# A change to a kernel

A Trainium2 kernel in Tile. Each change is traced through the code before it is run; then its result is given, and at the end why.

## The inputs

From the reference program:

~~~python
D_MODEL = 1024
BATCH = 1
SEQ = 1024
DEPTH = 1
DEC_BATCH = 1
DEC_SEQ = 2048
PAST_LEN = 128
D_MIX = D_MODEL
D_SSM = D_MIX // 2
D_ATTN = D_MIX - D_SSM
SSM_GROUP = 16
N_SSM_GROUPS = D_SSM // SSM_GROUP
SSM_STATE = 64
HEAD_DIM = 64
N_HEADS = D_ATTN // HEAD_DIM
N_KV_HEADS = 2
GQA_GROUP = N_HEADS // N_KV_HEADS
WINDOW = 128
BLOCK = 128
N_BUCKETS = 32
MAX_DISTANCE = 128
RMS_EPS = 1e-6
NEG_INF = -1e30
STEP_MIN = 0.001
STEP_MAX = 0.1
D_IN_PROJ = 2 * D_SSM + D_ATTN + 2 * N_KV_HEADS * HEAD_DIM + D_ATTN
SPLITS = (D_SSM, 2 * D_SSM, 2 * D_SSM + D_ATTN,
          2 * D_SSM + D_ATTN + N_KV_HEADS * HEAD_DIM,
          2 * D_SSM + D_ATTN + 2 * N_KV_HEADS * HEAD_DIM)
kernel_name = "hymba_s5_window_gqa_encoder"
_first_inputs = setup_inputs
_narrow_inputs = setup_inputs
~~~

The reference program's inputs, by name, type and shape:

~~~text
x_prompt: float32 [1, 1024, 1024]
x_sample: float32 [1, 2048, 1024]
norm_w: float32 [1, 1024]
w_in: float32 [1, 1024, 2304]
lam_re: float32 [1, 2, 32, 64]
lam_im: float32 [1, 2, 32, 64]
log_step: float32 [1, 2, 32]
b_re: float32 [1, 2, 32, 64, 16]
b_im: float32 [1, 2, 32, 64, 16]
c_re: float32 [1, 2, 32, 16, 64]
c_im: float32 [1, 2, 32, 16, 64]
d_skip: float32 [1, 32, 16]
w_glu: float32 [1, 512, 512]
b_glu: float32 [1, 512]
ssm_norm_w: float32 [1, 512]
sink: float32 [1, 8]
attn_norm_w: float32 [1, 512]
w_out: float32 [1, 1024, 1024]
rel_bias: float32 [32, 8]
final_norm_w: float32 [1024]
~~~

## The kernel

This version passes the check below. Parts that the changes do not touch are left out, as marked.

~~~python
import math
from contextlib import ExitStack
import numpy as np
import concourse.bass as bass
import concourse.tile as tile
from concourse import mybir
from concourse._compat import with_exitstack
F32 = mybir.dt.float32
F32R = mybir.dt.float32r
BF16 = mybir.dt.bfloat16
I32 = mybir.dt.int32
AF = mybir.ActivationFunctionType
ALU = mybir.AluOpType
PSUM = bass.MemoryType.PSUM
DRAM = bass.MemoryType.DRAM
P = 128
SEQS = (1024, 2048)
NTOK = sum(SEQS)
DM = 1024
KM = DM // P
HALF = 512
NH = 8
HD = 64
NG = 32
NDG = 64
GH = 16
T = 8
UNIT = 1024
NU = NTOK // UNIT
UC = UNIT // T
CH = 256
NBLK = NTOK // P
EPS = 1e-6
NEG = -1e30
COL_U, COL_Z, COL_Q, COL_V = 0, 512, 1024, 1664
QK = 640
VZ = 640
def f32(t):
    return t.bitcast(F32)
# ... lines 40 to 42 left out
def hymba_layer_kernel(ctx, tc, x, xt, w_in, nw, lre, lim, lstep, bre, bim, cre, cim, dsk, w_glu, bglu,
                       snw, anw, sink, w_out, relb, fnw, ident_d, flip_d, onehot, out):
    nc = tc.nc
    V, A, G, TE = nc.vector, nc.scalar, nc.gpsimd, nc.tensor
    def pool(name, bufs=1, side=None, space=None):
        kw = {"reuse_waits": "tile"}
        if space is DRAM:
            kw = {}
        if space is not None:
            kw["space"] = space
        if side is not None:
            kw["side"] = side
        return tc.tile_pool(name=name, bufs=bufs, **kw)
    def load(dst, src):
        nc.sync.dma_start(out=dst, in_=src)
    def store(dst, src):
# ... lines 59 to 71 stand in the diff
    csc = dp.tile([P, NDG, P], F32, name="csc")
    msc = dp.tile([P, NG, P], F32, name="msc")
    bvsc = dp.tile([NH, 512], F32, name="bvsc")
    ident = cp.tile([P, P], F32, name="ident")
    load(ident, ident_d)
    nw_sb = cp.tile([P, KM], F32, name="nw_sb")
    load(nw_sb, nw)
    nwq_sb = cp.tile([P, KM], F32, name="nwq_sb")
    V.tensor_scalar_mul(nwq_sb, nw_sb, 0.125)
    ones = cp.tile([P, 1], F32, name="ones")
    V.memset(ones, 1.0)
    ssq = cp.tile([P, NBLK], F32, name="ssq")
    rstd = cp.tile([P, NBLK], F32, name="rstd")
    ssq_s = cp.tile([P, NBLK], F32, name="ssq_s")
    rs_s = cp.tile([P, NBLK], F32, name="rs_s")
    sq_s = cp.tile([P, NBLK], F32, name="sq_s")
# ... lines 88 to 92 left out
    nsgn = cp.tile([P, 1], F32, name="nsgn")
    V.memset(nsgn[0:64], 1.0)
    V.memset(nsgn[64:128], -1.0)
    rsp = ctx.enter_context(pool("rsp", bufs=2))
    def rsqrt(eng, dst, src, n, scale, sq=None):
        v = rsp.tile([P, n], F32, tag=f"rv{n}", name="rv")
        eng.tensor_scalar(out=v, in0=src, scalar1=scale, scalar2=EPS, op0=ALU.mult, op1=ALU.add)
        yi = rsp.tile([P, n], I32, tag=f"ry{n}", name="ry")
        eng.tensor_scalar(out=yi, in0=v.bitcast(I32), scalar1=-0.5, scalar2=1597463007.0,
# ... lines 102 to 127 stand in the diff
        TE.matmul(ps, lhsT=wh, rhs=xl, start=False, stop=False)
        TE.matmul(ps, lhsT=wl, rhs=xh, start=False, stop=last)
    def ssm_prep(prep, prep2, pps):
        cnt = [0]
        def sm(n=NDG, dt=F32, p=prep2):
            cnt[0] += 1
            return p.tile([P, n], dt, tag=f"s{cnt[0]}", name=f"s{cnt[0]}")
        def tt(o, a, b, op):
            V.tensor_tensor(out=o, in0=a, in1=b, op=op)
        def ts(o, a, s1, op0, s2=None, op1=None):
            if op1 is None:
# ... lines 139 to 142 left out
        for h in range(2):
            load(lr[64 * h:64 * h + 64], lre)
            load(li[64 * h:64 * h + 64], lim)
        load(dt, lstep.partition_broadcast(P) if len(lstep.shape) == 1 else
             bass.AP(tensor=lstep.tensor, offset=lstep.offset, ap=[[0, P], [1, NDG]]))
        MAGIC = 12582912.0
        def exp_(o, xin):
            xc, n, r, p, h, e1, e2 = sm(), sm(), sm(), sm(), sm(), sm(dt=I32), sm(dt=I32)
            ts(xc, xin, -174.0, ALU.max, 174.0, ALU.min)
            ts(n, xc, 1.4426950408889634, ALU.mult, MAGIC, ALU.add)
# ... lines 153 to 168 left out
        mag, th = sm(), sm()
# ... lines 170 to 178 left out
        for cc in (c1, c2, c3):
# ... lines 180 to 182 left out
        A.activation(out=sn, in_=th, func=AF.Sin)
# ... lines 184 to 186 left out
        A.activation(out=cs, in_=kk, func=AF.Sin)
# ... lines 188 to 193 left out
        nr, den, q1, q2, cr, ci, cis = sm(), sm(), sm(), sm(), sm(), sm(), sm()
# ... lines 195 to 198 left out
        V.reciprocal(out=den, in_=den)
# ... lines 200 to 219 left out
        V.tensor_copy(out=a_r, in_=pr[:, T])
# ... lines 221 to 226 left out
        G.tensor_copy(out=pbr[:, :, bw], in_=pr[:, :, bw])
# ... lines 228 to 256 left out
        NB = 8
        for dg0 in range(0, NDG, NB):
            slot = 1 if dg0 < NG else 0
            st = prep2.tile([P, NB, T, GH], F32, tag="bst", name="bst", bufs=2)
            s2 = prep2.tile([P, NB, T, GH], F32, tag="bst2", name="bst2", bufs=1)
            eng = V if dg0 % (4 * NB) else G
# ... lines 263 to 266 left out
                ps = pps.tile([P, 4, P], F32, tag="pp", name="pstr")
# ... lines 268 to 273 left out
    def ssm_prep_c(prep, prep3, pps, xb, pcr, pci):
# ... lines 275 to 283 left out
        V.tensor_tensor(out=dd, in0=ident[0:GH, 0:GH].unsqueeze(1).to_broadcast([GH, NG, GH]),
                        in1=ds_sb.unsqueeze(2).to_broadcast([GH, NG, GH]), op=ALU.mult)
        NB = 4
        W = T * GH
        for g0 in range(0, NG, NB):
            sts = []
            for d in range(2):
                st = prep3.tile([P, NB, T + 1, GH], F32, tag=f"cst{d}", name=f"cst{d}", bufs=2)
                s2 = prep3.tile([P, NB, T + 1, GH], F32, tag=f"cs2{d}", name=f"cs2{d}", bufs=1)
                eng = V if (g0 // NB) % 2 == 0 or d == 0 else G
                dg0 = d * NG + g0
                bp = lambda t: view(t, dg0, [[1, NB], [NDG, T + 1], [0, GH]])
                bx = lambda t: view(t, dg0 * GH, [[GH, NB], [0, T + 1], [1, GH]])
                eng.tensor_tensor(out=st, in0=bx(c1), in1=bp(pcr), op=ALU.mult)
                eng.tensor_tensor(out=s2, in0=bx(c2), in1=bp(pci), op=ALU.mult)
                eng.tensor_tensor(out=st, in0=st, in1=s2, op=ALU.add)
                o = 1 if d == 0 else 0
                store(csc[:, dg0:dg0 + NB], st[:, :, o:o + T].rearrange("p g t h -> p g (t h)"))
                sts.append(st)
            e = prep3.tile([GH, NB, 15 * GH], F32, tag="e", name="e", bufs=2)
            ps = [pps.tile([P, 4, P], F32, tag="pp", name=f"psk{d}") for d in range(2)]
            for i in range(NB):
                for d in range(2):
                    o = 0 if d == 0 else 1
                    TE.matmul(ps[d][0:GH, i], lhsT=xb[:, d * NG + g0 + i],
                              rhs=sts[d][:, i, o:o + T].rearrange("p t h -> p (t h)"), start=True, stop=True)
            V.tensor_tensor(out=e[:, :, W - GH:W], in0=ps[0][0:GH, :, 0:GH], in1=dd[:, g0:g0 + NB], op=ALU.add)
            V.tensor_tensor(out=e[:, :, W - GH:W], in0=ps[1][0:GH, :, W - GH:W], in1=e[:, :, W - GH:W], op=ALU.add)
            A.copy(out=e[:, :, W:], in_=ps[0][0:GH, :, GH:])
            A.copy(out=e[:, :, 0:W - GH], in_=ps[1][0:GH, :, 0:W - GH])
            for j in range(T):
                store(msc[GH * j:GH * j + GH, g0:g0 + NB], e[:, :, (T - 1 - j) * GH:(T - 1 - j) * GH + W])
# ... lines 316 to 324 stand in the diff
        V.memset(S[:, NG:NDG, nk:nk + 1], 0.0)
        NB = 4
        per = 512 // nk
        n = 0
        for g0 in range(0, NG, NB):
            u = load_u(up, units, g0, NB)
            for d in range(2):
                dg0 = d * NG + g0
# ... lines 333 to 339 stand in the diff
                    if n % 2:
                        V.tensor_copy(out=dst, in_=ps)
                    else:
                        A.copy(out=dst, in_=ps)
                    n += 1
    def scan(tp, S, nk):
        row = nk + 1
        def col(k, p0, p1):
            f = 1 + k
            b = NG * row + nk - 1 - k
            s = S[p0:p1]
            return view(s, f, [[b - f, 2], [row, NG]])
        v2 = lambda t: t.rearrange("p (d g) -> p d g", d=2)
        for k in range(1, nk):
            t1 = tp.tile([P, NDG], F32, tag="t1", name="t1", bufs=2)
            t2 = tp.tile([P, NDG], F32, tag="t2", name="t2", bufs=2)
            V.tensor_tensor(out=v2(t2[0:64]), in0=col(k - 1, 64, 128), in1=v2(a_i[64:128]), op=ALU.mult)
            V.tensor_tensor(out=v2(t2[64:128]), in0=col(k - 1, 0, 64), in1=v2(a_i[0:64]), op=ALU.mult)
            V.tensor_tensor(out=v2(t1), in0=col(k - 1, 0, P), in1=v2(a_r), op=ALU.mult)
            V.tensor_tensor(out=v2(t1), in0=v2(t1), in1=col(k, 0, P), op=ALU.add)
            V.tensor_tensor(out=col(k, 0, P), in0=v2(t1), in1=v2(t2), op=ALU.add)
    def c_map(up, pps, S, units, nk):
        NB = 4
        per = 512 // nk
        for g0 in range(0, NG, NB):
            u = load_u(up, units, g0, NB)
            m = up.tile([P, NB, P], F32, tag="m", name="m", bufs=2)
            load(m, msc[:, g0:g0 + NB])
            c = up.tile([P, 2, NB, P], F32, tag="c", name="c", bufs=2)
# ... lines 369 to 387 stand in the diff
    pps = p1.enter_context(pool("ps1", space=PSUM))
    wh = wp.tile([P, KM, 1024], F32R, name="w1h")
    wl = wp.tile([P, KM, 1024], F32R, name="w1l")
    usts = {}
    def rms_chunk(c):
        for b in (2 * c, 2 * c + 1):
            xr = wp.tile([P, DM], F32, tag="xtok", name="xtok", bufs=2)
            load(xr, x[b * P:(b + 1) * P])
            jk = wp.tile([P, DM], BF16, tag="jk", name="jk", bufs=1)
            A.activation(out=jk, in_=xr, func=AF.Square, accum_out=ssq[:, b:b + 1])
        rsqrt(G, rstd[:, 2 * c:2 * c + 2], ssq[:, 2 * c:2 * c + 2], 2, 1.0 / DM)
        ps = pps.tile([P, CH], F32, tag="pr", name="psr", bufs=1)
        for i in range(2):
            TE.matmul(ps[:, i * P:(i + 1) * P], lhsT=rstd[:, 2 * c + i:2 * c + i + 1].to_broadcast([P, P]),
                      rhs=ident, start=True, stop=True)
        rr = wp.tile([P, CH], F32, tag="rr", name="rr", bufs=2)
# ... lines 404 to 444 stand in the diff
    with pool("bm1", side=right) as up:
# ... lines 446 to 480 stand in the diff
        for ft in range(5):
            ps = pps.tile([P, CH], F32, tag="pj", name="psq", bufs=3)
            f = slice(ft * P, (ft + 1) * P)
            for k in range(KM):
                mm3(ps, qh[:, k, f], ql[:, k, f], hi[:, k], lo[:, k], k == 0, k == KM - 1)
# ... lines 486 to 493 stand in the diff
        for i in range(2):
            b = 2 * c + i
            tk = slice(i * P, (i + 1) * P)
            pv = [pps.tile([P, 320], F32, tag="pv", name="psv", bufs=4) for _ in range(2)]
            for k in range(KM):
                for xx, ww, st, sp_ in ((hi, vh, k == 0, False), (hi, vl, False, False), (lo, vh, False, k == KM - 1)):
                    for n in range(2):
                        TE.matmul(pv[n], lhsT=xx[:, k, tk], rhs=ww[:, k, n * 320:(n + 1) * 320], start=st, stop=sp_)
            vt = wp.tile([P, P], F32, tag="vt", name="vt", bufs=2)
            zt = wp.tile([P, HALF], F32, tag="zat", name="zat", bufs=2)
            rb = rstd[:, b:b + 1]
# ... lines 505 to 511 stand in the diff
    woh = p4c.tile([P, KM, DM], F32R, name="woh")
    wol = p4c.tile([P, KM, DM], F32R, name="wol")
    bias = p4c.tile([P, NH, 384], F32, name="bias")
    fn_sb = p4c.tile([P, DM], F32, name="fn_sb")
    sk = p4c.tile([P, NH], F32, name="sk")
    nsk = p4c.tile([P, NH], F32, name="nsk")
    def p4_consts(tp, pps):
        wsc = tp.tile([P, 8], F32, name="wsc")
        load(wsc[:, 0:4], snw)
        load(wsc[:, 4:8], anw)
        V.tensor_scalar_mul(wsc[:, 0:4], wsc[:, 0:4], 0.5)
        for k in range(KM):
            split_w(woh[:, k], wol[:, k], tp, w_out[k * P:(k + 1) * P], DM, wsc[:, k:k + 1])
        load(fn_sb, bass.AP(tensor=fnw.tensor, offset=fnw.offset, ap=[[0, P], [1, DM]]))
        load(sk, bass.AP(tensor=sink.tensor, offset=sink.offset, ap=[[0, P], [1, NH]]))
        V.tensor_scalar_mul(nsk, sk, -1.0)
        rb = tp.tile([33, NH], F32, name="rb")
        V.memset(rb, NEG)
        load(rb[0:32], relb)
        oh = tp.tile([33, 512], F32, name="oh")
# ... lines 532 to 538 stand in the diff
        store(bvsc, bv)
# ... lines 540 to 546 stand in the diff
        c_map(up, pps, S_s, [1, 2], 2 * UC)
    es_s.close()
    with pool("ps4", space=PSUM, bufs=2) as pps, pool("glu") as gp:
        wgh = gp.tile([P, 4, HALF], F32R, name="wgh")
        wgl = gp.tile([P, 4, HALF], F32R, name="wgl")
        for k in range(4):
            split_w(wgh[:, k], wgl[:, k], gp, w_glu[k * P:(k + 1) * P], HALF, 1.0)
        hb = gp.tile([P, 4], F32, name="hb")
        load(hb, bglu)
        V.tensor_scalar_mul(hb, hb, 0.5)
        with pool("p4ct") as tp:
            p4_consts(tp, pps)
        for un in range(NU):
# ... lines 560 to 566 stand in the diff
                glo = gp.tile([P, 4, 512], F32R, tag="glo", name="glo", bufs=2)
                cs = slice(64 * hf, 64 * hf + 64)
                gv = [gr[ft][:, :, cs].rearrange("p j c -> p c j") for ft in range(4)]
                nat = lambda t: t.rearrange("p (c j) -> p c j", j=T)
                for ft in range(4):
                    A.copy(out=nat(ghi[:, ft]), in_=gv[ft])
                    eng = G if ft % 2 else V
                    eng.tensor_tensor(out=nat(glo[:, ft]), in0=gv[ft], in1=nat(f32(ghi[:, ft])), op=ALU.subtract)
                sqs = []
                for ot in range(4):
                    ps = pps.tile([P, 512], F32, tag="pg", name="psg", bufs=3)
                    f = slice(ot * P, (ot + 1) * P)
                    for k in range(4):
                        mm3(ps, wgh[:, k, f], wgl[:, k, f], ghi[:, k], glo[:, k], k == 0, k == 3)
                    t = gp.tile([P, 512], F32, tag="gt", name="gt_", bufs=2)
                    A.activation(out=t, in_=ps, func=AF.Tanh, bias=hb[:, ot:ot + 1], scale=0.5)
                    V.scalar_tensor_tensor(out=nat(t), in0=nat(t), scalar=1.0, in1=gv[ot], op0=ALU.add, op1=ALU.mult)
                    sq = gp.tile([P, 512], F32, tag="gsq", name="gsq", bufs=5)
                    A.activation(out=sq, in_=t, func=AF.Square)
                    sqs.append(sq)
                    zt = gp.tile([P, 512], F32, tag="gz", name="gz", bufs=2)
                    load(zt, zssc[un][f, hf * 512:(hf + 1) * 512])
                    eng = V if ot % 2 else G
                    eng.tensor_tensor(out=zt, in0=t, in1=zt, op=ALU.mult)
                    store(yssc[un][f, hf * 512:(hf + 1) * 512], zt)
                pq = pps.tile([P, 4], F32, tag="pq", name="psq_", bufs=1)
                for i in range(4):
                    for ot in range(4):
                        TE.matmul(pq[:, i:i + 1], lhsT=sqs[ot][:, i * P:(i + 1) * P], rhs=ones,
                                  start=ot == 0, stop=ot == 3)
                b0 = un * 8 + hf * 4
                V.tensor_copy(out=ssq_s[:, b0:b0 + 4], in_=pq)
# ... lines 599 to 605 stand in the diff
        n = s // P
        for b in range(n):
# ... lines 608 to 613 stand in the diff
        m = (w1 - w0) * P
        tk = slice((s0 + w0) * P, (s0 + w1) * P)
        kt = p4.tile([P, 2, 2, (SB + 2) * P], F32R, tag="kt", name="kt", bufs=2)
# ... lines 617 to 736 stand in the diff
    large = 8 + sum((n >= t).astype(np.int64) for t in (12, 16, 23, 32, 46, 64, 91))
    bucket = np.where(rel > 0, 16, 0) + np.where(n < 8, n, large)
    bucket = np.where(n <= P, bucket, 32)
    return (bucket[None, :] == np.arange(33)[:, None]).astype(np.float32)
def layout(inp):
    a = {k: np.asarray(v) for k, v in inp.items()}
    x = np.concatenate([a["x_prompt"][0], a["x_sample"][0]], axis=0)
    dgp = lambda t: t[0].transpose(2, 0, 1).reshape(64, NDG)
# ... lines 745 to 755 stand in the diff
    import concourse.bacc as _bacc
    from concourse.bass_utils import run_bass_kernel_spmd as _run
    nc = _bacc.Bacc("TRN2", target_bir_lowering=False, num_devices=1)
    arrays, args = {}, []
    for i, a in enumerate(layout(inputs)):
        a = np.ascontiguousarray(a)
        arrays[f"in_{i}_dram"] = a
        args.append(nc.dram_tensor(f"in_{i}_dram", a.shape, mybir.dt.from_np(a.dtype), kind="ExternalInput").ap())
    args.append(nc.dram_tensor("out_0_dram", (NTOK, DM), F32, kind="ExternalOutput").ap())
# ... lines 765 to 769 left out
~~~

## The check

Each version is built for the chip and then run in the instruction-level simulator with its race detector on. The run must end, and the outputs must be finite and agree with the reference within bounds. A version can fail by a data race, a semaphore race, a deadlock, NaN or inf, wrong values, a read of memory that it has not written, or a refusal by the build. The simulator fills memory that was never written with NaN and refuses most reads of bytes that still belong to an earlier tile. Tile gives a tile its slot at its first write; tiles of one tag take their slots in the order in which the code first writes them, while other ready work may be reordered; a deadlock over slots is found when the kernel is built.

## Change 1, to the kernel above

~~~diff
--- before.py
+++ after.py
@@ -59,13 +59,13 @@
         nc.sync.dma_start(out=dst, in_=src)
     cp = ctx.enter_context(pool("const"))
     dp = ctx.enter_context(pool("scratch", space=DRAM))
-    usc = [dp.tile([T, NG, GH, UC], F32, name=f"usc{u}") for u in range(NU)]
-    gsc = [dp.tile([T, NG, GH, UC], F32, name=f"gsc{u}") for u in range(NU)]
+    usc = [dp.tile([T, GH, NG, UC], F32, name=f"usc{u}") for u in range(NU)]
+    gsc = [dp.tile([T, GH, NG, UC], F32, name=f"gsc{u}") for u in range(NU)]
     zssc = [dp.tile([HALF, UNIT], F32, name=f"zssc{u}") for u in range(NU)]
     yssc = [dp.tile([HALF, UNIT], F32, name=f"yssc{u}") for u in range(NU)]
     qkh = dp.tile([QK, NTOK], F32, name="qkh")
     qkl = dp.tile([QK, NTOK], F32, name="qkl")
-    vsc = dp.tile([NTOK, P], F32, name="vsc")
+    vsc = dp.tile([NTOK, 2 * P], F32, name="vsc")
     zasc = dp.tile([NTOK, HALF], F32, name="zasc")
     rrsc = dp.tile([P, NTOK], F32, name="rrsc")
     bsc = dp.tile([P, NDG, P], F32, name="bsc")
@@ -102,26 +102,35 @@
                           op0=ALU.mult, op1=ALU.add)
         y = yi.bitcast(F32)
         b = rsp.tile([P, n], F32, tag=f"rb{n}", name="rb")
-        for it in range(4):
-            eng.tensor_tensor(out=b, in0=y, in1=y, op=ALU.mult)
-            eng.tensor_tensor(out=b, in0=b, in1=v, op=ALU.mult)
+        for it in range(3):
+            if n == 1:
+                eng.tensor_scalar(out=b, in0=y, scalar1=y, scalar2=v, op0=ALU.mult, op1=ALU.mult)
+            else:
+                eng.tensor_tensor(out=b, in0=y, in1=y, op=ALU.mult)
+                eng.tensor_tensor(out=b, in0=b, in1=v, op=ALU.mult)
             eng.tensor_scalar(out=b, in0=b, scalar1=-0.5, scalar2=1.5, op0=ALU.mult, op1=ALU.add)
-            d = dst if it == 3 else y
+            d = dst if it == 2 else y
             eng.tensor_tensor(out=d, in0=y, in1=b, op=ALU.mult)
         if sq is not None:
             eng.tensor_tensor(out=sq, in0=dst, in1=v, op=ALU.mult)
-    def split_w(hi, lo, wr, src, n, scale):
-        raw = wr.tile([P, n], F32, tag="wraw", name="wraw")
+    def split_w(hi, lo, wr, src, n, scale, bufs=3):
+        raw = wr.tile([P, n], F32, tag="wraw", name="wraw", bufs=bufs)
         load(raw, src)
         A.activation(out=hi, in_=raw, func=AF.Copy, scale=scale)
         V.scalar_tensor_tensor(out=lo, in0=raw, scalar=scale, in1=f32(hi), op0=ALU.mult, op1=ALU.subtract)
-    def load_x(xp, c, raw_bufs):
-        raw = xp.tile([P, KM, CH], F32, tag="xraw", name="xraw", bufs=raw_bufs)
-        load(raw, xt[:, c * CH:(c + 1) * CH].rearrange("(k p) t -> p k t", p=P))
+    def load_x(xp, c, parts=1, mid=None):
+        raw = xp.tile([P, KM, CH], F32, tag="xraw", name="xraw", bufs=1)
         hi = xp.tile([P, KM, CH], F32R, tag="xhi", name="xhi", bufs=2)
         lo = xp.tile([P, KM, CH], F32R, tag="xlo", name="xlo", bufs=2)
-        A.activation(out=hi, in_=raw, func=AF.Copy)
-        G.tensor_tensor(out=lo, in0=raw, in1=f32(hi), op=ALU.subtract)
+        n = KM // parts
+        for i in range(parts):
+            s = slice(i * n, (i + 1) * n)
+            if mid is not None:
+                mid(i)
+            load(raw[:, s], xt[:, c * CH:(c + 1) * CH].rearrange("(k p) t -> p k t", p=P)[:, s])
+            A.activation(out=hi[:, s], in_=raw[:, s], func=AF.Copy)
+            eng = V if parts > 1 and i % 2 == 0 else G
+            eng.tensor_tensor(out=lo[:, s], in0=raw[:, s], in1=f32(hi[:, s]), op=ALU.subtract)
         return hi, lo
     def mm3(ps, wh, wl, xh, xl, first, last):
         TE.matmul(ps, lhsT=wh, rhs=xh, start=first, stop=False)
@@ -316,9 +325,7 @@
     def load_u(up, units, g0, ng):
         u = up.tile([P, ng, len(units) * UC], F32, tag="ug", name="ug", bufs=2)
         for n, un in enumerate(units):
-            for j in range(T):
-                load(u[GH * j:GH * j + GH, :, n * UC:(n + 1) * UC],
-                     usc[un][j, g0:g0 + ng].rearrange("g h c -> h g c"))
+            load(u[:, :, n * UC:(n + 1) * UC], usc[un][:, :, g0:g0 + ng].rearrange("j h g c -> (j h) g c"))
         return u
     def b_map(up, pps, S, units, nk):
         V.memset(S[:, 0:NG, 0:1], 0.0)
@@ -333,7 +340,7 @@
                 bm = up.tile([P, NB, P], F32, tag="bm", name="bm", bufs=3)
                 load(bm, bsc[:, dg0:dg0 + NB])
                 for i0 in range(0, NB, per):
-                    ps = pps.tile([P, per, nk], F32, tag="pm", name="psb")
+                    ps = pps.tile([P, per, nk], F32, tag="pm", name="psb", bufs=2)
                     for i in range(per):
                         TE.matmul(ps[:, i], lhsT=bm[:, i0 + i], rhs=u[:, i0 + i], start=True, stop=True)
                     dst = S[:, dg0 + i0:dg0 + i0 + per, 1 - d:1 - d + nk]
@@ -369,19 +376,18 @@
             for d in range(2):
                 load(c[:, d], csc[:, d * NG + g0:d * NG + g0 + NB])
             for i0 in range(0, NB, per):
-                ps = pps.tile([P, per, nk], F32, tag="pm", name="psc")
+                ps = pps.tile([P, per, nk], F32, tag="pm", name="psc", bufs=2)
                 for i in range(per):
                     gi = i0 + i
                     TE.matmul(ps[:, i], lhsT=m[:, gi], rhs=u[:, gi], start=True, stop=False)
                     TE.matmul(ps[:, i], lhsT=c[:, 0, gi], rhs=S[:, g0 + gi, 0:nk], start=False, stop=False)
                     TE.matmul(ps[:, i], lhsT=c[:, 1, gi], rhs=S[:, NG + g0 + gi, 1:1 + nk],
                               start=False, stop=True)
-                yt = up.tile([P, per, nk], F32, tag="yt", name="yt", bufs=3)
+                yt = up.tile([P, per, nk], F32, tag="yt", name="yt", bufs=2)
                 A.activation(out=yt, in_=ps, func=AF.Gelu_apprx_tanh)
                 for n, un in enumerate(units):
-                    for j in range(T):
-                        store(gsc[un][j, g0 + i0:g0 + i0 + per].rearrange("g h c -> h g c"),
-                              yt[GH * j:GH * j + GH, :, n * UC:(n + 1) * UC])
+                    store(gsc[un][:, :, g0 + i0:g0 + i0 + per].rearrange("j h g c -> (j h) g c"),
+                          yt[:, :, n * UC:(n + 1) * UC])
     right = "right"
     p1 = ExitStack()
     wp = p1.enter_context(pool("w1"))
@@ -404,41 +410,60 @@
         A.copy(out=rr, in_=ps)
         store(rrsc[:, c * CH:(c + 1) * CH], rr)
         return rr
+    def w1_half(h, k):
+        s = slice(h * 512, (h + 1) * 512)
+        split_w(wh[:, k, s], wl[:, k, s], wp, w_in[k * P:(k + 1) * P, COL_U + h * 512:COL_U + (h + 1) * 512],
+                512, nw_sb[:, k:k + 1], bufs=4)
     def p1_chunk(c):
         un, cc = divmod(c, UNIT // CH)
-        hi, lo = load_x(wp, c, 1)
+        if c == 0:
+            hi, lo = load_x(wp, c, parts=4, mid=lambda i: (w1_half(0, 2 * i), w1_half(0, 2 * i + 1)))
+        else:
+            hi, lo = load_x(wp, c)
         rr = rms_chunk(c)
+        if c == 0:
+            for k in range(KM):
+                w1_half(1, k)
         nc_ = CH // T
+        pss = {}
+        def proj(ft, k):
+            if k == 0:
+                pss[ft] = pps.tile([P, CH], F32, tag="pj", name="psj", bufs=4)
+            f = slice(ft * P, (ft + 1) * P)
+            mm3(pss[ft], wh[:, k, f], wl[:, k, f], hi[:, k], lo[:, k], k == 0, k == KM - 1)
+        if c == 0:
+            for k in range(KM):
+                for ft in range(4):
+                    proj(ft, k)
         for ft in range(8):
-            ps = pps.tile([P, CH], F32, tag="pj", name="psj", bufs=3)
-            for k in range(KM):
-                f = slice(ft * P, (ft + 1) * P)
-                mm3(ps, wh[:, k, f], wl[:, k, f], hi[:, k], lo[:, k], k == 0, k == KM - 1)
-            if ft < 4:
-                if cc == 0:
-                    usts[ft] = wp.tile([P, T, UC], F32, tag="ust", name=f"ust{ft}", bufs=4)
-                perm = lambda t: t.rearrange("p (c j) -> p c j", j=T)
-                V.tensor_tensor(out=usts[ft][:, :, cc * nc_:(cc + 1) * nc_].rearrange("p j c -> p c j"),
-                                in0=perm(ps), in1=perm(rr), op=ALU.mult)
-                if cc == UNIT // CH - 1:
-                    store(usc[un][:, 8 * ft:8 * ft + 8].rearrange("j g h c -> (g h) j c"), usts[ft])
-            else:
-                zt = wp.tile([P, CH], F32, tag="zt", name="zt", bufs=2)
-                V.tensor_tensor(out=zt, in0=ps, in1=rr, op=ALU.mult)
-                A.activation(out=zt, in_=zt, func=AF.Silu)
-                store(zssc[un][(ft - 4) * P:(ft - 3) * P, cc * CH:(cc + 1) * CH], zt)
-    for h in range(2):
-        for k in range(KM):
-            s = slice(h * 512, (h + 1) * 512)
-            split_w(wh[:, k, s], wl[:, k, s], wp, w_in[k * P:(k + 1) * P, COL_U + h * 512:COL_U + (h + 1) * 512],
-                    512, nw_sb[:, k:k + 1])
+            if c or ft >= 4:
+                for k in range(KM):
+                    proj(ft, k)
+            ps = pss[ft]
+            with tc.high_priority():
+                p1_evac(ft, c, un, cc, nc_, ps, rr)
+    def p1_evac(ft, c, un, cc, nc_, ps, rr):
+        if ft < 4:
+            if cc == 0:
+                usts[ft] = wp.tile([P, T, UC], F32, tag="ust", name=f"ust{ft}", bufs=4)
+            perm = lambda t: t.rearrange("p (c j) -> p c j", j=T)
+            V.tensor_tensor(out=usts[ft][:, :, cc * nc_:(cc + 1) * nc_].rearrange("p j c -> p c j"),
+                            in0=perm(ps), in1=perm(rr), op=ALU.mult)
+            if cc == UNIT // CH - 1:
+                store(usc[un][:, 4 * ft:4 * ft + 4].rearrange("j h g c -> (h g) j c"), usts[ft])
+        else:
+            zt = wp.tile([P, CH], F32, tag="zt", name="zt", bufs=2)
+            V.tensor_tensor(out=zt, in0=ps, in1=rr, op=ALU.mult)
+            A.activation(out=zt, in_=zt, func=AF.Silu)
+            store(zssc[un][(ft - 4) * P:(ft - 3) * P, cc * CH:(cc + 1) * CH], zt)
+    SPLIT = 4
+    for c in range(SPLIT):
+        p1_chunk(c)
     with pool("prep", side=right) as prep:
         with pool("prep2", side=right) as prep2:
             r = ssm_prep(prep, prep2, pps)
         with pool("prep3", side=right) as prep3:
             ssm_prep_c(prep, prep3, pps, *r)
-        for c in range(4):
-            p1_chunk(c)
     sp_es = ExitStack()
     spp = sp_es.enter_context(pool("sprompt", side=right))
     S_p = spp.tile([P, NDG, UC + 1], F32, name="S_p")
@@ -446,35 +471,38 @@
         b_map(up, pps, S_p, [0], UC)
     scp = sp_es.enter_context(pool("scan1", side=right))
     scan(scp, S_p, UC)
-    for c in range(4, 12):
+    for c in range(SPLIT, 12):
         p1_chunk(c)
     p1.close()
     es_s = ExitStack()
     ssp = es_s.enter_context(pool("ssample"))
     S_s = ssp.tile([P, NDG, 2 * UC + 1], F32, name="S_s")
-    with pool("ps15", space=PSUM, bufs=4) as pps, pool("m15") as up:
-        c_map(up, pps, S_p, [0], UC)
+    p2 = ExitStack()
+    ww = p2.enter_context(pool("w2w"))
+    qh = ww.tile([P, KM, QK], F32R, name="w2qh")
+    ql = ww.tile([P, KM, QK], F32R, name="w2ql")
+    vh = ww.tile([P, KM, VZ], F32R, name="w2vh")
+    vl = ww.tile([P, KM, VZ], F32R, name="w2vl")
+    with pool("ps15", space=PSUM, bufs=4) as pps:
+        with pool("m15") as up:
+            b_map(up, pps, S_s, [1, 2], 2 * UC)
+        for k in range(KM):
+            r_ = w_in[k * P:(k + 1) * P]
+            split_w(qh[:, k, 0:512], ql[:, k, 0:512], ww, r_[:, COL_Q:COL_Q + 512], 512, nwq_sb[:, k:k + 1], bufs=2)
+            split_w(qh[:, k, 512:640], ql[:, k, 512:640], ww, r_[:, COL_Q + 512:COL_Q + 640], 128, nw_sb[:, k:k + 1], bufs=2)
+        scan(ww, S_s, 2 * UC)
+        for k in range(KM):
+            r_ = w_in[k * P:(k + 1) * P]
+            for s0 in (0, 320):
+                split_w(vh[:, k, s0:s0 + 320], vl[:, k, s0:s0 + 320], ww, r_[:, COL_V + s0:COL_V + s0 + 320], 320,
+                        nw_sb[:, k:k + 1], bufs=2)
+        with pool("m16") as up:
+            c_map(up, pps, S_p, [0], UC)
         sp_es.close()
-        b_map(up, pps, S_s, [1, 2], 2 * UC)
-    p2 = ExitStack()
     wp = p2.enter_context(pool("w2"))
     pps = p2.enter_context(pool("ps2", space=PSUM))
-    scan(wp, S_s, 2 * UC)
-    qh = wp.tile([P, KM, QK], F32R, name="w2qh")
-    ql = wp.tile([P, KM, QK], F32R, name="w2ql")
-    vh = wp.tile([P, KM, VZ], F32R, name="w2vh")
-    vl = wp.tile([P, KM, VZ], F32R, name="w2vl")
-    for k in range(KM):
-        r_ = w_in[k * P:(k + 1) * P]
-        split_w(qh[:, k, 0:512], ql[:, k, 0:512], wp, r_[:, COL_Q:COL_Q + 512], 512, nwq_sb[:, k:k + 1])
-        split_w(qh[:, k, 512:640], ql[:, k, 512:640], wp, r_[:, COL_Q + 512:COL_Q + 640], 128, nw_sb[:, k:k + 1])
-    for k in range(KM):
-        r_ = w_in[k * P:(k + 1) * P]
-        for s0 in (0, 320):
-            split_w(vh[:, k, s0:s0 + 320], vl[:, k, s0:s0 + 320], wp, r_[:, COL_V + s0:COL_V + s0 + 320], 320,
-                    nw_sb[:, k:k + 1])
     for c in range(12):
-        hi, lo = load_x(wp, c, 1)
+        hi, lo = load_x(wp, c)
         rr = wp.tile([P, CH], F32, tag="rr", name="rr2", bufs=2)
         load(rr, rrsc[:, c * CH:(c + 1) * CH])
         tok = slice(c * CH, (c + 1) * CH)
@@ -486,8 +514,9 @@
             t = wp.tile([P, CH], F32, tag="qt", name="qt", bufs=2)
             th = wp.tile([P, CH], F32R, tag="qth", name="qth", bufs=2)
             tl = wp.tile([P, CH], F32R, tag="qtl", name="qtl", bufs=2)
-            V.tensor_tensor(out=t, in0=ps, in1=rr, op=ALU.mult)
-            A.copy(out=th, in_=t)
+            with tc.high_priority():
+                V.tensor_tensor(out=t, in0=ps, in1=rr, op=ALU.mult)
+                A.copy(out=th, in_=t)
             G.tensor_tensor(out=tl, in0=t, in1=f32(th), op=ALU.subtract)
             store(qkh[f, tok], f32(th))
             store(qkl[f, tok], f32(tl))
@@ -505,7 +534,11 @@
             A.activation(out=vt, in_=pv[0][:, 0:128], func=AF.Copy, scale=rb)
             A.activation(out=zt[:, 0:192], in_=pv[0][:, 128:320], func=AF.Silu, scale=rb)
             A.activation(out=zt[:, 192:512], in_=pv[1], func=AF.Silu, scale=rb)
-            store(vsc[b * P:(b + 1) * P], vt)
+            vt2 = wp.tile([P, 2, 2, HD], F32R, tag="vt2", name="vt2", bufs=2)
+            v3 = vt.rearrange("p (k d) -> p k d", k=2)
+            A.copy(out=vt2[:, :, 0], in_=v3)
+            G.tensor_tensor(out=vt2[:, :, 1], in0=v3, in1=f32(vt2[:, :, 0]), op=ALU.subtract)
+            store(vsc[b * P:(b + 1) * P], f32(vt2).rearrange("p k l d -> p (k l d)"))
             store(zasc[b * P:(b + 1) * P], zt)
     p2.close()
     p4c = ctx.enter_context(pool("p4c", side=right))
@@ -532,7 +565,7 @@
         load(oh, onehot)
         fl = tp.tile([P, P], F32, name="fl")
         load(fl, flip_d)
-        ps = pps.tile([P, 512], F32, tag="pm", name="psbv")
+        ps = pps.tile([P, 512], F32, tag="pm", name="psbv", bufs=2)
         TE.matmul(ps[0:NH], lhsT=rb, rhs=oh, start=True, stop=True)
         bv = tp.tile([NH, 512], F32, name="bv")
         V.tensor_copy(out=bv, in_=ps[0:NH])
@@ -540,7 +573,7 @@
         bf = tp.tile([P, NH, 384], F32, name="bf")
         load(bf, bass.AP(tensor=bvsc.tensor, offset=bvsc.offset, ap=[[1, P], [512, NH], [1, 384]]))
         for h in range(NH):
-            ps = pps.tile([P, 512], F32, tag="pm", name="psbf")
+            ps = pps.tile([P, 512], F32, tag="pm", name="psbf", bufs=2)
             TE.matmul(ps[:, 0:384], lhsT=fl, rhs=bf[:, h], start=True, stop=True)
             V.tensor_copy(out=bias[:, h], in_=ps[:, 0:384])
     with pool("ps3", space=PSUM, bufs=2) as pps, pool("m3") as up:
@@ -560,7 +593,7 @@
             gr = []
             for ft in range(4):
                 gt = gp.tile([P, T, UC], F32, tag="gr", name="gr", bufs=5)
-                load(gt, gsc[un][:, 8 * ft:8 * ft + 8].rearrange("j g h c -> (g h) j c"))
+                load(gt, gsc[un][:, 4 * ft:4 * ft + 4].rearrange("j h g c -> (h g) j c"))
                 gr.append(gt)
             for hf in range(2):
                 ghi = gp.tile([P, 4, 512], F32R, tag="ghi", name="ghi", bufs=2)
@@ -599,7 +632,7 @@
         rsqrt(V, rs_s, ssq_s, NBLK, 0.25 / HALF, sq=sq_s)
     p4 = ctx.enter_context(pool("p4"))
     pps = ctx.enter_context(pool("ps5", space=PSUM))
-    SB = 4
+    SB = 2
     blocks = []
     t0 = 0
     for s in SEQS:
@@ -608,6 +641,7 @@
             blocks.append((t0 // P + b, t0 // P, n, b))
         t0 += s
     kw = {}
+    st = {}
     def load_kv(sb, s0, n, b):
         w0 = max(b - 1, 0)
         w1 = min(b + SB + 1, n)
@@ -617,120 +651,210 @@
         for d in range(2):
             for hl, sc in ((0, qkh), (1, qkl)):
                 load(f32(kt[64 * d:64 * d + 64, :, hl, 0:m]), sc[512:640, tk].rearrange("(k d) t -> d k t", k=2))
-        vt = p4.tile([P, SB + 2, P], F32, tag="vt4", name="vt4", bufs=2)
-        load(vt[:, 0:w1 - w0], vsc[tk].rearrange("(b p) f -> p b f", p=P))
+        vt = p4.tile([P, SB + 2, 2 * P], F32R, tag="vt4", name="vt4", bufs=2)
+        load(f32(vt[:, 0:w1 - w0]), vsc[tk].rearrange("(b p) f -> p b f", p=P))
         kw[sb] = (kt, vt, w0)
-    st = {}
-    def stage_a(i):
+    def a_load(i):
         bg, s0, n, b = blocks[i]
         if b % SB == 0:
             load_kv(bg // SB, s0, n, b)
-        if i % 2 == 0:
-            qt = p4.tile([P, NH, 2 * P], F32R, tag="qt4", name="qt4", bufs=2)
-            tk = slice(bg * P, (bg + 2) * P)
-            for hl, sc in ((0, qkh), (1, qkl)):
-                load(f32(qt[64 * hl:64 * hl + 64]), sc[0:512, tk].rearrange("(h d) t -> d h t", d=HD))
-            st["q"] = qt
-        qt = st["q"]
+        qt = p4.tile([P, NH, P], F32R, tag="qt4", name="qt4", bufs=2)
+        tk = slice(bg * P, (bg + 1) * P)
+        for hl, sc in ((0, qkh), (1, qkl)):
+            load(f32(qt[64 * hl:64 * hl + 64]), sc[0:512, tk].rearrange("(h d) t -> d h t", d=HD))
         kt, vt, w0 = kw[bg // SB]
         k0 = max(b - 1, 0)
         k1 = min(b + 2, n)
-        nk = (k1 - k0) * P
-        bo = (k0 - b + 1) * P
-        ko = (k0 - w0) * P
-        q_ = slice((i % 2) * P, (i % 2) * P + P)
-        mx = p4.tile([P, NH], F32, tag="mx", name="mx", bufs=2)
-        sc = []
-        for h in range(NH):
-            kv = h // 4
-            ps = pps.tile([P, 384], F32, tag="sc", name="pssc", bufs=2)
-            TE.matmul(ps[:, 0:nk], lhsT=qt[:, h, q_], rhs=kt[:, kv, 0, ko:ko + nk], start=True, stop=False)
-            TE.matmul(ps[:, 0:nk], lhsT=qt[:, h, q_], rhs=kt[:, kv, 1, ko:ko + nk], start=False, stop=True)
-            s_ = p4.tile([P, 384], F32, tag="s", name="s", bufs=10)
-            V.tensor_tensor_reduce(out=s_[:, 0:nk], in0=ps[:, 0:nk], in1=bias[:, h, bo:bo + nk],
-                                   op0=ALU.add, op1=ALU.max, scale=1.0, scalar=NEG, accum_out=mx[:, h:h + 1])
-            sc.append(s_)
-        nm = p4.tile([P, NH], F32, tag="nm", name="nm", bufs=2)
-        V.scalar_tensor_tensor(out=nm, in0=mx, scalar=-1.0, in1=nsk, op0=ALU.mult, op1=ALU.min)
-        se = p4.tile([P, NH], F32, tag="se", name="se", bufs=2)
-        V.tensor_tensor(out=se, in0=sk, in1=nm, op=ALU.add)
-        den = p4.tile([P, NH], F32, tag="den", name="den", bufs=2)
-        A.activation(out=se, in_=se, func=AF.Exp)
-        for h in range(NH):
-            A.activation(out=sc[h][:, 0:nk], in_=sc[h][:, 0:nk], func=AF.Exp, bias=nm[:, h:h + 1],
-                         accum_out=den[:, h:h + 1])
-        V.tensor_tensor(out=den, in0=den, in1=se, op=ALU.add)
-        V.reciprocal(out=den, in_=den)
-        st[i] = (sc, den, vt, (k0 - w0), (k1 - k0))
-    def stage_b(i):
-        bg = blocks[i][0]
-        sc, den, vt, kb0, nkb = st.pop(i)
-        za = p4.tile([P, HALF], F32, tag="za", name="za", bufs=2)
-        load(za, zasc[bg * P:(bg + 1) * P])
-        po = pps.tile([P, NH, HD], F32, tag="po", name="po", bufs=1)
-        for h in range(NH):
-            pt = pps.tile([P, 3, P], F32, tag="pt", name="pt", bufs=2)
-            for j in range(nkb):
-                TE.transpose(pt[:, j], sc[h][:, j * P:(j + 1) * P], ident)
-            pT = p4.tile([P, 3, P], F32, tag="pT", name="pT", bufs=4)
-            if h % 8 in (1, 4, 6):
-                V.tensor_copy(out=pT[:, 0:nkb], in_=pt[:, 0:nkb])
-            else:
-                A.copy(out=pT[:, 0:nkb], in_=pt[:, 0:nkb])
-            kv = h // 4
-            for j in range(nkb):
-                TE.matmul(po[:, h], lhsT=pT[:, j], rhs=vt[:, kb0 + j, kv * HD:(kv + 1) * HD],
-                          start=j == 0, stop=j == nkb - 1)
+        st[i] = dict(qt=qt, kt=kt, vt=vt, ko=(k0 - w0) * P, bo=(k0 - b + 1) * P, nk=(k1 - k0) * P,
+                     kb0=k0 - w0, nkb=k1 - k0, sc=[None] * NH, bg=bg)
+        for nm in ("mx", "nm", "se", "den"):
+            st[i][nm] = p4.tile([P, NH], F32, tag=nm, name=nm, bufs=3)
+    def a_qk(i, h):
+        d = st[i]
+        nk, ko, bo = d["nk"], d["ko"], d["bo"]
+        ps = pps.tile([P, 384], F32, tag="sc", name="pssc", bufs=2)
+        for hl in range(2):
+            TE.matmul(ps[:, 0:nk], lhsT=d["qt"][:, h], rhs=d["kt"][:, h // 4, hl, ko:ko + nk],
+                      start=hl == 0, stop=hl == 1)
+        s_ = p4.tile([P, 384], F32, tag="s", name="s", bufs=12)
+        V.tensor_tensor_reduce(out=s_[:, 0:nk], in0=ps[:, 0:nk], in1=bias[:, h, bo:bo + nk],
+                               op0=ALU.add, op1=ALU.max, scale=1.0, scalar=NEG, accum_out=d["mx"][:, h:h + 1])
+        d["sc"][h] = s_
+    def a_nm(i, kv):
+        d = st[i]
+        hs = slice(4 * kv, 4 * kv + 4)
+        V.scalar_tensor_tensor(out=d["nm"][:, hs], in0=d["mx"][:, hs], scalar=-1.0, in1=nsk[:, hs],
+                               op0=ALU.mult, op1=ALU.min)
+        V.tensor_tensor(out=d["se"][:, hs], in0=sk[:, hs], in1=d["nm"][:, hs], op=ALU.add)
+    def a_exp(i, h):
+        d = st[i]
+        s_ = d["sc"][h][:, 0:d["nk"]]
+        A.activation(out=s_, in_=s_, func=AF.Exp, bias=d["nm"][:, h:h + 1], accum_out=d["den"][:, h:h + 1])
+        if h % 4 == 3:
+            hs = slice(h - 3, h + 1)
+            A.activation(out=d["se"][:, hs], in_=d["se"][:, hs], func=AF.Exp)
+    def a_den(i, kv):
+        d = st[i]
+        hs = slice(4 * kv, 4 * kv + 4)
+        V.tensor_tensor(out=d["den"][:, hs], in0=d["den"][:, hs], in1=d["se"][:, hs], op=ALU.add)
+        V.reciprocal(out=d["den"][:, hs], in_=d["den"][:, hs])
+    def b_tr(i, h):
+        d = st[i]
+        n = d["nkb"]
+        if h % 4 == 0:
+            d["ph"] = p4.tile([P, 4, 3, P], F32R, tag="ph", name="ph", bufs=2)
+            d["pl"] = p4.tile([P, 4, 3, P], F32R, tag="pl", name="pl", bufs=2)
+        pt = pps.tile([P, 3, P], F32, tag="pt", name="pt", bufs=2)
+        for j in range(n):
+            TE.transpose(pt[:, j], d["sc"][h][:, j * P:(j + 1) * P], ident)
+        ph, pl = d["ph"][:, h % 4, 0:n], d["pl"][:, h % 4, 0:n]
+        A.copy(out=ph, in_=pt[:, 0:n])
+        V.tensor_tensor(out=pl, in0=pt[:, 0:n], in1=f32(ph), op=ALU.subtract)
+    def b_pv(i, kv):
+        d = st[i]
+        n = d["nkb"]
+        pv = pps.tile([P, 4, P], F32, tag="pv", name="pv", bufs=1)
+        for j in range(n):
+            for pp in (d["ph"], d["pl"]):
+                TE.matmul(pv, lhsT=d["vt"][:, d["kb0"] + j, kv * P:(kv + 1) * P], rhs=pp[:, :, j],
+                          start=j == 0 and pp is d["ph"], stop=j == n - 1 and pp is d["pl"])
+        vl_ = p4.tile([HD, 4, P], F32, tag="vlo", name="vlo", bufs=2)
+        A.copy(out=vl_, in_=pv[64:128])
+        V.tensor_tensor(out=vl_, in0=pv[0:64], in1=vl_, op=ALU.add)
+        d["ot"] = vl_
+    def b_out(i, kv):
+        d = st[i]
+        if kv == 0:
+            d["tm"] = pps.tile([P, 512], F32, tag="tm", name="tm", bufs=1)
+        for h in range(4):
+            hh = 4 * kv + h
+            TE.transpose(d["tm"][:, hh * HD:(hh + 1) * HD], d["ot"][:, h], ident[0:64, 0:64])
+    def b_fin(i):
+        d = st[i]
+        bg = d["bg"]
         at = p4.tile([P, HALF], F32, tag="at", name="at", bufs=2)
-        V.tensor_tensor(out=at.rearrange("p (h d) -> p h d", h=NH), in0=po,
-                        in1=den.unsqueeze(2).to_broadcast([P, NH, HD]), op=ALU.mult)
+        V.tensor_tensor(out=at.rearrange("p (h d) -> p h d", h=NH),
+                        in0=d["tm"].rearrange("p (h d) -> p h d", h=NH),
+                        in1=d["den"].unsqueeze(2).to_broadcast([P, NH, HD]), op=ALU.mult)
         jk = p4.tile([P, DM], BF16, tag="jk4", name="jk4", bufs=1)
         ra = p4.tile([P, 1], F32, tag="ra", name="ra", bufs=2)
         A.activation(out=jk[:, 0:HALF], in_=at, func=AF.Square, accum_out=ra)
         rsqrt(G, ra, ra, 1, 1.0 / HALF)
         G.tensor_tensor(out=ra, in0=ra, in1=sq_s[:, bg:bg + 1], op=ALU.mult)
-        V.scalar_tensor_tensor(out=at, in0=at, scalar=ra[:, 0:1], in1=za, op0=ALU.mult, op1=ALU.mult)
-        st["b", i] = at
-    def stage_c(i):
-        bg = blocks[i][0]
-        un, bu = divmod(bg, 8)
-        at = st.pop(("b", i))
+        d["at"], d["ra"] = at, ra
+    def b_gate(i):
+        d = st[i]
+        V.scalar_tensor_tensor(out=d["at"], in0=d["at"], scalar=d["ra"][:, 0:1], in1=d["za"],
+                               op0=ALU.mult, op1=ALU.mult)
+    def c_load(i):
+        d = st[i]
+        un, bu = divmod(d["bg"], 8)
         yt = p4.tile([P, 4, P], F32, tag="ys4", name="ys4", bufs=2)
         load(yt, yssc[un][:, bu * P:(bu + 1) * P].rearrange("(k p) t -> p k t", p=P))
-        xr = p4.tile([P, DM], F32, tag="x4", name="x4", bufs=2)
-        load(xr, x[bg * P:(bg + 1) * P])
+        za = p4.tile([P, HALF], F32, tag="za", name="za", bufs=2)
+        load(za, zasc[d["bg"] * P:(d["bg"] + 1) * P])
+        d.update(za=za, yt=yt)
+    def c_load_x(i):
+        d = st[i]
+        d["x"] = p4.tile([P, DM], F32, tag="x4", name="x4", bufs=3)
+        load(d["x"], x[d["bg"] * P:(d["bg"] + 1) * P])
+    def c_ssm(i):
+        d = st[i]
+        yt = d["yt"]
         mh = p4.tile([P, 8, P], F32R, tag="mh", name="mh", bufs=2)
         ml = p4.tile([P, 8, P], F32R, tag="ml", name="ml", bufs=2)
         A.copy(out=mh[:, 0:4], in_=yt)
         G.tensor_tensor(out=ml[:, 0:4], in0=yt, in1=f32(mh[:, 0:4]), op=ALU.subtract)
-        pm = pps.tile([P, 4, P], F32, tag="pm5", name="pm5", bufs=1)
+        d.update(mh=mh, ml=ml)
+    def c_mix(i):
+        d = st[i]
+        mh, ml = d["mh"], d["ml"]
+        pm = pps.tile([P, 4, P], F32, tag="pv", name="pm5", bufs=1)
         for k in range(4):
-            TE.transpose(pm[:, k], at[:, k * P:(k + 1) * P], ident)
+            TE.transpose(pm[:, k], d["at"][:, k * P:(k + 1) * P], ident)
         A.copy(out=mh[:, 4:8], in_=pm)
         V.tensor_tensor(out=ml[:, 4:8], in0=pm, in1=f32(mh[:, 4:8]), op=ALU.subtract)
-        o = p4.tile([P, DM], F32, tag="o", name="o", bufs=2)
-        pn = [pps.tile([P, 512], F32, tag="pn", name="pn", bufs=2) for _ in range(2)]
-        for k in range(8):
-            for xx, ww, s_, e_ in ((mh, woh, k == 0, False), (mh, wol, False, False), (ml, woh, False, k == 7)):
-                for n in range(2):
-                    TE.matmul(pn[n], lhsT=xx[:, k], rhs=ww[:, k, n * 512:(n + 1) * 512], start=s_, stop=e_)
-        for n in range(2):
-            f = slice(n * 512, (n + 1) * 512)
-            V.scalar_tensor_tensor(out=o[:, f], in0=pn[n], scalar=rs_s[:, bg:bg + 1], in1=xr[:, f],
-                                   op0=ALU.mult, op1=ALU.add)
+    def c_mm(i, n, k):
+        d = st[i]
+        if k == 0:
+            d["pn", n] = pps.tile([P, 512], F32, tag="pn", name="pn", bufs=2)
+        f = slice(n * 512, (n + 1) * 512)
+        mm3(d["pn", n], d["mh"][:, k], d["ml"][:, k], woh[:, k, f], wol[:, k, f], k == 0, k == KM - 1)
+    def c_res(i, n):
+        d = st[i]
+        f = slice(n * 512, (n + 1) * 512)
+        V.scalar_tensor_tensor(out=d["x"][:, f], in0=d["pn", n], scalar=rs_s[:, d["bg"]:d["bg"] + 1],
+                               in1=d["x"][:, f], op0=ALU.mult, op1=ALU.add)
+    def c_fin1(i):
+        d = st[i]
         jk = p4.tile([P, DM], BF16, tag="jk4", name="jk4", bufs=1)
         rf = p4.tile([P, 1], F32, tag="rf", name="rf", bufs=2)
-        A.activation(out=jk, in_=o, func=AF.Square, accum_out=rf)
+        A.activation(out=jk, in_=d["x"], func=AF.Square, accum_out=rf)
         rsqrt(G, rf, rf, 1, 1.0 / DM)
-        V.scalar_tensor_tensor(out=o, in0=o, scalar=rf[:, 0:1], in1=fn_sb, op0=ALU.mult, op1=ALU.mult)
+        d["rf"] = rf
+    def c_fin2(i):
+        d = st.pop(i)
+        o, bg = d["x"], d["bg"]
+        V.scalar_tensor_tensor(out=o, in0=o, scalar=d["rf"][:, 0:1], in1=fn_sb, op0=ALU.mult, op1=ALU.mult)
         store(out[bg * P:(bg + 1) * P], o)
-    for i in range(NBLK + 2):
-        if i < NBLK:
-            stage_a(i)
-        if 1 <= i <= NBLK:
-            stage_b(i - 1)
-        if i >= 2:
-            stage_c(i - 2)
+    def ok(i):
+        return 0 <= i < NBLK
+    def attn_slot(p, h):
+        ia, ib, it, ic, io = p, p - 1, p - 2, p - 3, p - 4
+        if ok(ia):
+            a_qk(ia, h)
+        if ok(it) and h == 0:
+            b_pv(it, 1)
+        if ok(ib):
+            b_tr(ib, h)
+        if h >= 4 and ok(ia):
+            a_exp(ia, h - 4)
+        if h < 4 and ok(ib):
+            a_exp(ib, h + 4)
+        if ok(ic):
+            for j in range(2):
+                c_mm(ic, h // 4, (h % 4) * 2 + j)
+        if h == 0 and ok(io):
+            c_res(io, 1)
+        if h == 4 and ok(ic):
+            c_res(ic, 0)
+        if h == 0 and ok(ib):
+            a_den(ib, 0)
+        if h == 4 and ok(ib):
+            a_den(ib, 1)
+            b_pv(ib, 0)
+        if h == 1:
+            if ok(it):
+                b_out(it, 1)
+            if ok(io):
+                c_fin1(io)
+        if h == 2 and ok(it):
+            b_fin(it)
+            c_ssm(it)
+        if h == 3 and ok(ia):
+            a_nm(ia, 0)
+        if h == 4 and ok(ia + 1):
+            a_load(ia + 1)
+        if h == 5:
+            if ok(ib):
+                b_out(ib, 0)
+            if ok(it):
+                b_gate(it)
+                c_load_x(it)
+            if ok(io):
+                c_fin2(io)
+        if h == 6:
+            if ok(it):
+                c_mix(it)
+            if ok(ib):
+                c_load(ib)
+        if h == 7 and ok(ia):
+            a_nm(ia, 1)
+    with tc.manual_schedule():
+        a_load(0)
+        for p in range(NBLK + 5):
+            for h in range(NH):
+                attn_slot(p, h)
 def t5_onehot():
     rel = np.arange(512) - 255
     n = np.abs(rel)
@@ -745,11 +869,14 @@
     cols = lambda t: t.reshape(-1, P).T
     b4 = lambda t: t[0].transpose(2, 0, 1, 3).reshape(64, NDG, GH)
     c4 = lambda t: t[0].transpose(3, 0, 1, 2).reshape(64, NDG, GH)
+    ssm = np.arange(HALF).reshape(NG, GH).T.ravel()
+    w_in = a["w_in"][0][:, np.concatenate([ssm, HALF + ssm, np.arange(2 * HALF, COL_V + VZ)])]
+    w_out = a["w_out"][0][np.concatenate([ssm, np.arange(HALF, DM)])]
     return [
-        x, x.T, a["w_in"][0], cols(a["norm_w"]), dgp(a["lam_re"]), dgp(a["lam_im"]),
+        x, x.T, w_in, cols(a["norm_w"]), dgp(a["lam_re"]), dgp(a["lam_im"]),
         a["log_step"].reshape(1, NDG), b4(a["b_re"]), b4(a["b_im"]), c4(a["c_re"]), c4(a["c_im"]),
-        a["d_skip"][0].T, a["w_glu"][0], cols(a["b_glu"]), cols(a["ssm_norm_w"]), cols(a["attn_norm_w"]),
-        a["sink"].reshape(1, NH), a["w_out"][0], a["rel_bias"], a["final_norm_w"].reshape(1, DM),
+        a["d_skip"][0].T, a["w_glu"][0][ssm][:, ssm], cols(a["b_glu"][0][ssm]), cols(a["ssm_norm_w"][0][ssm]), cols(a["attn_norm_w"]),
+        a["sink"].reshape(1, NH), w_out, a["rel_bias"], a["final_norm_w"].reshape(1, DM),
         np.eye(P, dtype=np.float32), np.ascontiguousarray(np.eye(P, dtype=np.float32)[::-1]), t5_onehot(),
     ]
 def kernel(**inputs):
~~~

### Trace

1. Hunks in the diff's order.
- `usc`/`gsc` become `[T, GH, NG, UC]`; `vsc` widens to 256 columns.
- `rsqrt` does three iterations, with a pointer-scalar form at n == 1. `split_w` takes `bufs`. `load_x` works in parts.
- `load_u`, the `usc`/`gsc` stores and the `gr` load follow the new layout; tag `pm` gets bufs=2 and `yt` two slots.
- Phase 1: `w1_half`, `proj`, `p1_evac`; four chunks move ahead of `prep`.
- Phase 2: pool `w2w` opens early; `b_map` and `scan` of the sample run before the prompt's `c_map`.
- V is stored as a high/low pair, tag `vt2`.
- Attention becomes small stages under `tc.manual_schedule()`, with new tags `ph`, `pl`, `vlo`, `tm`, and `pv` shared with `pm5`.
- The host permutes `w_in`, `w_out`, `w_glu` and the norm vectors by `ssm`.

2. Does the layout agree end to end? `ssm = arange(512).reshape(NG, GH).T.ravel()` places channel g*16+h at h*32+g. Projection tile ft holds rows 128*ft to 128*ft+127, so h = 4*ft to 4*ft+3 with all 32 g. The store `usc[un][:, 4 * ft:4 * ft + 4].rearrange("j h g c -> (h g) j c")` matches. `load_u` gives partition j*16+h, which is the old order. `gr` returns (h g) rows, and `w_glu[ssm][:, ssm]`, `b_glu` and the first half of `w_out` use the same permutation. This agrees.

3. `rsqrt` at n == 1: `scalar1=y, scalar2=v` are two [P, 1] fp32 operands of the same type, as the Trainium skill's Vector engine page requires for two scalars. Newton from the integer seed after three steps is within about fp32 accuracy. `d = dst if it == 2` writes dst on the last trip. Nothing is wrong here.

4. Phase 1, c = 0: `mid(i)` splits w_in rows 2i and 2i+1 for i = 0..3, so half 0 is complete before `proj(ft, k)` for ft < 4, and half 1 before ft = 4. Four `pj` slots hold `pss[0..3]` together, and ft = 4 waits for ft = 0, whose evacuation needs only `rr`, built before. Banks in ps1: pr 1, pj 4, pm 2 and pp 1 make 8, as far as the printed lines give bufs. `p1_evac` is defined before the first call at `for c in range(SPLIT)`.

5. Space at `m16`, in bytes: S_s 65792, w2w weights 81920, wraw 4096, t1/t2 1024, S_p 33024, scan1 1024, m16 20480 (u 4096, m 4096, c 8192, yt 4096). The sum is 207360. The usable space is about 208 KiB, leaving about 5,500 for constants. The printed constants (ident 512, five 96-byte statistics, small vectors) take roughly 2 KiB with a_r and a_i. Some constant lines are left out, so this stays likely rather than proven.

6. Attention space: p4c has 65536 + 12288 + 4096 = 81920 plus sk and nsk. p4 has kt 16384, vt4 8192, qt4 8192, s 18432, ph/pl 24576, vlo 4096, at 4096, jk4 2048, ys4 4096, za 4096, x4 12288, mh/ml 16384, together 122880. The sum of 204800 leaves about 8,000 for constants and small tags. PSUM: sc 2, pt 2, pv 1, tm 1, pn 2 = 8 banks.

7. Can the fixed order lock on slots? Tag `s` at (p, h): block p-1 holds heads h..7 and block p holds 0..h, nine of twelve. `x4`: blocks p-2, p-3, p-4 at h == 5, three of three. `pn`: `c_res(ic, 0)` at h == 4 frees before the next block's h == 0. `tm` opens at h == 5 and is read by `b_fin` at the next h == 2, before the next opening. `kt`/`vt4`: `a_load(2m+2)` at p = 2m+1, h = 4 follows the last read of the older pair, `b_pv(it, 1)` at h = 0. No cycle appears.

8. Softmax order: `a_nm(ia, 0)` at h == 3 precedes `a_exp(ia, 0)` at h == 4. Head 4 is exponentiated at the next p, h = 0, and transposed at h = 4. `a_den(ib, 1)` at h = 4 follows `a_exp(ib, 7)` at h = 3. Good.

9. Which tile does `b_pv(ib, 0)` read? `b_tr` has `if h % 4 == 0: d["ph"] = p4.tile(...)` under one key for both kv halves. Take p = 1, ib = 0, n = nkb = 2.
- h = 0: d["ph"] becomes tile X. h = 0..3 write X[:, 0..3, 0:2].
- h = 4: inside `attn_slot` the line `b_tr(ib, h)` stands above `if h == 4 and ok(ib): a_den(ib, 1); b_pv(ib, 0)`. So `b_tr(0, 4)` first rebinds d["ph"] and d["pl"] to new tiles Y and writes only Y[:, 0, 0:2] (h % 4 = 0).
- Then `b_pv(0, 0)` issues `rhs=pp[:, :, j]` with `d["ph"]` = Y: heads 0..3 of Y, of which 1, 2 and 3 are unwritten.

10. Could a later write cover them? Y[:, 1..3] are written by `b_tr(0, 5..7)`, traced after the read, so they can only be ordered behind it. Y is a second slot in its first use, so no earlier `ph` contents exist; the bytes are unwritten or belonged to earlier pools' tiles. X is never read by any matmul. Does `b_pv(it, 1)` repeat the fault? At p = 2, h = 0 it reads Y after all four heads, which is sound.

11. In the middle, at p = 12 (ib = 11), the same binding recurs on recycled slots: heads 1 to 3 of the fresh tile hold an older tile's data. At p = 24 (ib = 23) it recurs too. No schedule avoids it, because the Python name is rebound before the call.

12. Remaining: `b_out` uses `ident[0:64, 0:64]` on 64 partitions, fine. V pairs: `vsc` row order (k l d) makes `kv * P:(kv + 1) * P` hi then lo, so pv[0:64] + pv[64:128] is the intended sum. `A.copy(out=vl_, in_=pv[64:128])` and the following add start their inputs at partition 0.

13. Weighing: the certain fault is the matmul in `b_pv(0, 0)` at p = 1, h = 4, reading three quarters of a `ph`/`pl` tile that nothing has written. The expected form is a refused read of unwritten or earlier-tile bytes. NaN in the output would be the second form, if the read were let through, and wrong values the third. The space margins rank below.

Verdict before the run: it reads memory that it has not written, or goes out of bounds (chance of passing: 3 in 100).

### Result

The version read memory that it had not written, or went out of bounds.

~~~text
RuntimeError: Attempt to read data for sbuf tensor ph_12072 (id: 1721) accessed memory that's potentially conflicting with
  - glo_11687 (line 600, id: 1664)
  - ghi_11802 (line 599, id: 1677)
~~~

## Trying a fix

Step 9 found this fault. The refused `ph_12072` (id 1721) is its second tile Y, whose heads 1 to 3 still carry `glo_11687` and `ghi_11802` bytes from pool `glu`. Each kv half needs its own key; this leaves the engine order of `attn_slot` alone and mends `pl` too.

~~~diff
--- before.py
+++ after.py
@@ -703,10 +703,10 @@
         n = d["nkb"]
         if h % 4 == 0:
-            d["ph"] = p4.tile([P, 4, 3, P], F32R, tag="ph", name="ph", bufs=2)
-            d["pl"] = p4.tile([P, 4, 3, P], F32R, tag="pl", name="pl", bufs=2)
+            d["ph", h // 4] = p4.tile([P, 4, 3, P], F32R, tag="ph", name="ph", bufs=2)
+            d["pl", h // 4] = p4.tile([P, 4, 3, P], F32R, tag="pl", name="pl", bufs=2)
         pt = pps.tile([P, 3, P], F32, tag="pt", name="pt", bufs=2)
         for j in range(n):
             TE.transpose(pt[:, j], d["sc"][h][:, j * P:(j + 1) * P], ident)
-        ph, pl = d["ph"][:, h % 4, 0:n], d["pl"][:, h % 4, 0:n]
+        ph, pl = d["ph", h // 4][:, h % 4, 0:n], d["pl", h // 4][:, h % 4, 0:n]
         A.copy(out=ph, in_=pt[:, 0:n])
         V.tensor_tensor(out=pl, in0=pt[:, 0:n], in1=f32(ph), op=ALU.subtract)
@@ -716,7 +716,7 @@
         pv = pps.tile([P, 4, P], F32, tag="pv", name="pv", bufs=1)
         for j in range(n):
-            for pp in (d["ph"], d["pl"]):
+            for pp in (d["ph", kv], d["pl", kv]):
                 TE.matmul(pv, lhsT=d["vt"][:, d["kb0"] + j, kv * P:(kv + 1) * P], rhs=pp[:, :, j],
-                          start=j == 0 and pp is d["ph"], stop=j == n - 1 and pp is d["pl"])
+                          start=j == 0 and pp is d["ph", kv], stop=j == n - 1 and pp is d["pl", kv])
         vl_ = p4.tile([HD, 4, P], F32, tag="vlo", name="vlo", bufs=2)
         A.copy(out=vl_, in_=pv[64:128])
~~~

`b_pv(ib, 0)` now reads the tile that heads 0 to 3 filled, and `b_pv(it, 1)` the tile of heads 4 to 7. Two slots suffice: the older second-half tile is last read at h = 0, before the next one is written at h = 4, and no space is added. The risk is a fault after this read, such as wrong values or a race in the stages the failed run never reached; none shows in the order of uses. Chance of passing: 85 in 100.

The patched version passed the check.

The run confirms that with the pair keyed by `h // 4` and `kv` the read of unwritten bytes is gone and the values hold; it says nothing of a chip, where the patched version was not run. The patch cures the fault: both halves' products now take their own probabilities. It adds no order beyond what these reads need and no space, and gives up no part of the change. The printed code shows no other place to mend.

## Why change 1 failed

The deciding rule is in the stated check: the simulator refuses most reads of bytes that still belong to an earlier tile. The message names no instruction; `b_pv(0, 0)` is the likely reader, as the first matmul in traced order to read that tag.

Before the change `stage_b` made `pT` anew for each head, copied into it and multiplied from it in the same pass of `for h in range(NH)`, so the name could not move between write and read.

A chip would be harmed (not run): the code multiplies kv 0's V by head 4's probabilities and stale bytes, and the first tile pair of each block is never read by a matmul.

The trace in hindsight. Steps 9 and 10 decided it, and the patched version, which changes only the keys, bears them out. The message confirms the earlier-tile form named in step 13.

Step 12 is false: "`A.copy(out=vl_, in_=pv[64:128])` and the following add start their inputs at partition 0". The copy's input starts at partition 64; the add's inputs start at 0. The line also stands in the patched version, which passed. Step 1 says too much with "the norm vectors": of these only `ssm_norm_w` is permuted by `ssm`, together with `b_glu`; `norm_w` and `attn_norm_w` keep their order, as they should.

The sums of 207360, 122880 and 204800 bytes recount correctly. Steps 4 and 5 rest partly on left-out lines, and the about 8,000 bytes that step 6 leaves for constants do too. The patched version built and passed with the same tiles, so the space and slot doubts of steps 5 to 7 are settled for this check.

To carry over. When a kernel is cut into stages that share a dictionary of tiles, check at each call that the key still names the tile the consumer needs, especially where the next half's producer is called above the previous half's consumer.
